# A change to a kernel

A Trainium2 kernel in raw Bass. Each change is traced through the code before it is run; then its result is given, and at the end why.

## The inputs

From the reference program:

~~~python
D_MODEL = 1024
BATCH = 1
SEQ = 256
DEPTH = 2
GRID_W = 64
CTX_LEN = 256
N_MOD = 9
D_FF = 2816
EPS = 1e-6
ROPE_BASE = 10000.0
RET_WIDTH = D_MODEL // 2
RET_HEADS = 4
RET_HEAD_DIM = RET_WIDTH // RET_HEADS
RET_CHUNK = 128
S5_WIDTH = D_MODEL - RET_WIDTH
S5_GROUP = 16
S5_GROUPS = S5_WIDTH // S5_GROUP
S5_STATE = 64
S5_DT_MIN = 0.001
S5_DT_MAX = 0.1
AB_IN_WIDTH = 4 * RET_WIDTH + S5_WIDTH
NA_HEADS = 16
NA_HEAD_DIM = D_MODEL // NA_HEADS
NA_KH_MAX = 8
NA_KW = 16
NA_QBLOCK_W = 16
NA_KSPAN_W = 2 * NA_KW
NEG_INF = -1e30
kernel_name = "hybrid_retention_s5_natten_macaron_dit"
~~~

The reference program's inputs, by name, type and shape:

~~~text
x: float32 [1, 256, 1024]
c: float32 [1, 1024]
ctx: float32 [1, 256, 1024]
c_ctx: float32 [1024]
w_mod: float32 [2, 1024, 9216]
b_mod: float32 [2, 9216]
norm_g: float32 [2, 3, 1024]
ffn_w1: float32 [2, 2, 1024, 5632]
ffn_w2: float32 [2, 2, 2816, 1024]
w_in_ab: float32 [1, 1024, 2560]
w_out_ab: float32 [1, 1024, 1024]
ret_decay_logit: float32 [1, 2, 4]
s5_lam_re: float32 [1, 2, 32, 64]
s5_lam_im: float32 [1, 2, 32, 64]
s5_log_dt: float32 [1, 2, 32]
s5_b_re: float32 [1, 2, 32, 64, 16]
s5_b_im: float32 [1, 2, 32, 64, 16]
s5_c_re: float32 [1, 2, 32, 16, 64]
s5_c_im: float32 [1, 2, 32, 16, 64]
s5_d: float32 [1, 512]
s5_glu_w: float32 [1, 512, 512]
s5_glu_b: float32 [1, 512]
na_w_qkv: float32 [1, 1024, 3072]
na_w_o: float32 [1, 1024, 1024]
na_rpb: float32 [1, 16, 15, 31]
final_g: float32 [1024]
~~~

## The kernel

This version passes the check below. Parts that the changes do not touch are left out, as marked.

~~~python
from contextlib import ExitStack
import numpy as np
import concourse.bass as bass
from concourse import mybir
F32 = mybir.dt.float32
F32R = mybir.dt.float32r
ALU = mybir.AluOpType
ACT = mybir.ActivationFunctionType
AX = mybir.AxisListType
P = 128
D = 1024
KT = D // P
NCTX = 256
NLAT = 256
T = NCTX + NLAT
HALVES = ((0, 0, NCTX), (1, NCTX, T))
# ... lines 17 to 19 left out
GRID_W = 64
NH = 16
# ... lines 22 to 24 left out
CHUNKS = N_MOD * KT
# ... lines 26 to 57 left out
TWO_PI = float(np.nextafter(np.float32(2 * np.pi), np.float32(0)))
# ... lines 59 to 139 left out
def program(nc, i, out):
    with ExitStack() as ctx:
        def sem(name):
            return ctx.enter_context(nc.semaphore(name))
# ... lines 144 to 154 left out
        a_hi = sbuf("a_hi", [P, KT, T], F32R)
        a_lo = sbuf("a_lo", [P, KT, T], F32R)
# ... lines 157 to 165 left out
        modv = sbuf("modv", [P, 2 * CHUNKS, 2])
        mod_acc = sbuf("mod_acc", [P, 2, 2, 2])
        gain = sbuf("gain", [P, 2, KT])
# ... lines 169 to 171 left out
        scaled = sbuf("scaled", [P, 2, T])
        normed = sbuf("normed", [P, 2, T])
# ... lines 174 to 178 left out
        ps_mod, ps_sum = bank[2], bank[3]
# ... lines 180 to 210 left out
                    b_raw = sbuf("b_raw", [P, 2, 32, 16], F32, prep)
                    bt = sbuf("bt", [P, 4, 512], F32, prep)
                cp = sbuf("cp", [P, 2, 2, 2, 10, 32], F32, s5)
                skip = sbuf("skip", [32, 16, 32], F32, s5)
                pows = sbuf("pows", [P, 2, 32, 4], F32, s5)
                wpows = sbuf("wpows", [P, 2, 32, 4], F32, s5)
                r4 = sbuf("r4", [P, 32], F32, s5)
                turns = sbuf("turns", [P, 32], F32, s5)
            with ExitStack() as ret:
                decay = sbuf("decay", [P, 3, 2, 512], F32, ret)
                sig = sbuf("sig", [P, 4, T], F32, ret)
                hstd = sbuf("hstd", [P, 16], F32, ret)
                hrstd = sbuf("hrstd", [P, 16], F32, ret)
                sbuf("gap", [P, 5632 - 3072 - 2048 - 32], F32, ret)
                gs = sbuf("gs", [P, 4, T], F32, ret)
                scores = sbuf("scores", [P, 4, T], F32, ret)
                cross = sbuf("cross", [P, 3, 512], F32, ret)
        heads = us[:].rearrange("p (m q) j -> p m (q j)", m=4)
        y = cond[:].rearrange("p v (a j) -> p (v a) j", a=2)
        pt = stat[:, 0:1024].rearrange("p (n c) -> p n c", c=32)
        kint = bt[:, 0, 0:32].bitcast(mybir.dt.int32)
        with ExitStack() as na:
            q_t = sbuf("q_t", [P, KT, NLAT], F32, na)
            k_t = sbuf("k_t", [P, KT, T], F32, na)
            v_tok = sbuf("v_tok", [P, 4, D], F32, na)
            prob_t = sbuf("prob_t", [P, 4, T], F32, na)
            negmax = sbuf("negmax", [P, UNITS], F32, na)
            rowsum = sbuf("rowsum", [P, UNITS], F32, na)
            recip = sbuf("recip", [P, UNITS], F32, na)
            bias = sbuf("bias", [P, NH, 6, GRID_W], F32, na)
        const_in, columns_in, h_in, cond_in = sem("const_in"), sem("columns_in"), sem("h_in"), sem("cond_in")
        set_done = sem("set_done")
        cond_ready = sem("cond_ready")
        w_in = [sem("w_in0"), sem("w_in1")]
        hi_ready, lo_ready = sem("hi_ready"), sem("lo_ready")
        pe_done = sem("pe_done")
        ps_free = [sem("ps_free0"), sem("ps_free1")]
        mod_in = [sem("mod_in0"), sem("mod_in1")]
        start_in = [sem(f"start_in{n}") for n in range(FIRST_UNITS // 2)]
        scale_in = [sem(f"scale_in{n}") for n in range(4)]
        start_product, start_copied, start_turned = sem("start_product"), sem("start_copied"), sem("start_turned")
        mod_summed, mod_ready = sem("mod_summed"), sem("mod_ready")
        sil_ready, g_split = sem("sil_ready"), sem("g_split")
        sq_ready, sq_summed = sem("sq_ready"), sem("sq_summed")
        total_ready, std_ready = sem("total_ready"), sem("std_ready")
# ... lines 256 to 262 stand in the diff
            "rows", "loads", "skip", "act", "tanh", "sin", "b", "pads", "us_act", "wprod", "w", "cprod", "c", "present",
            "ang", "magic", "frac", "abs", "tables", "turned", "vt", "v", "kmm", "k", "rot", "z", "rates", "scan",
            "back", "x", "y", "gelu")}
        ret_sem = {n: sem("ret_" + n) for n in (
            "loads", "gam_in", "qk", "swapped", "rope", "gam", "exp1", "slope", "least", "cross", "exp2", "mask", "s", "p", "o",
            "osq", "kept", "gated", "sum", "std", "rstd", "spread", "mixed", "cast", "mix", "y_split", "ymix")}
        na_sem = {n: sem("na_" + n) for n in (
            "bias", "masked", "s", "added", "max", "exp", "recip", "scaled", "turned", "copied", "o",
            "hi", "mix")}
        out_stored = sem("out_stored")
        NORM_OF = (0, 2, 3, 5)
        FFN_T0 = (0, 0, 0, NCTX)
        NORM_T0 = (0, 0, 0, 0, 0, NCTX, NCTX)
        AFTER_NORM = ("ffn0.up0", "s5_in", "ffn1.up0", "ffn2.up0", "na_k", "ffn3.up0")
        def width(segment):
            if "down" in segment:
                return BLOCKS[int(segment[-1])] * P
            return 4 * 256 if segment == "glu" else 2048
        def g_base(segment):
            return 22 * int(segment[3]) + (BLOCKS[0] if segment.endswith("1") else 0)
        def segment_of(n):
            for s in ORDER:
                if BASE[s] <= n < BASE[s] + SIZE[s]:
                    return s
            return None
        def halves(t0):
            return [x for x in HALVES if x[1] >= t0]
        def col(norm, which):
            return (norm // 3) * N_MOD * KT + (3 * (norm % 3) + which) * KT
        NORM_BESIDE = {"ffn0.down1": 1, "ab_out": 2, "ffn1.down1": 3, "ffn2.down1": 4, "na_out": 5, "ffn3.down1": 6}
        def norm_first(norm):
            return 0 if norm == 0 else (KT - 1 if "down" in last_h_tile(norm) else KT - 2)
        def last_h_tile(norm):
            return {1: "ffn0.down1", 2: "ab_out", 3: "ffn1.down1", 4: "ffn2.down1", 5: "na_out", 6: "ffn3.down1"}[norm]
        vt = sq[:].rearrange("p s (n j) -> p s n j", n=4)
        rot = scaled[:].rearrange("p n (d r j) -> p n d r j", d=2, r=2)
        back = normed[:].rearrange("p n (d r j) -> p n d r j", d=2, r=2)
        zs = sq_acc[:].rearrange("p (d r j) -> p d r j", d=2, r=2)
        lgam = pt[:, 31, 0:8]
        log_rates = cond_k[:].rearrange("p k v -> p (k v)")
        lg = [pt[:, 31, 8 * n:8 * n + 8] for n in range(1, 4)] + [log_rates[:, 0:8], log_rates[:, 8:16], columns[:, C_COND:C_COND + 8]]
# ... lines 304 to 309 stand in the diff
        block = ctx.enter_context(nc.Block())
        def early(value, n):
            return isinstance(value, int) and value < n
        def mod_at(segment, it, slot):
            first, per, begin, count = MOD_BESIDE.get(segment, (0, 0, 0, 0))
            if slot >= per or early(it, begin):
                return None
            if begin + count < SIZE[segment] // 2 and not early(it, begin + count):
                return None
            return first + per * (it - begin) + slot if begin else first + per * it + slot
        score_bank = [ps_all[:, 0:2, :], banks[:, 2:4, :]]
        PAIRS = UNITS // 2
        def pair_of(j):
            return j // 2, j % 2, 2 * (j % 2)
        def q_(name):
            return pt[:, STATE.index(name), :]
        def c_products(engine, b, to, x):
            qd = slice(4 * b, 4 * b + 4)
            for n, (p, z) in enumerate(x):
                c = c_in[:, p, qd, :].rearrange("p c (a k) -> p c a k", a=1).broadcast_to([P, 4, 4, 16])
                l = pows[:, z, qd, :].rearrange("p c (n a) -> p c n a", a=1).broadcast_to([P, 4, 4, 16])
                ins = engine.tensor_tensor(to[n].rearrange("p (c n k) -> p c n k", c=4, n=4), c, l, ALU.mult)
            return ins
        def c_combine(engine, b, ri, of, op):
            for g in range(2):
                at = slice(64 * g, 64 * g + 64)
                ins = engine.tensor_tensor(cp[at, b % 2, :, ri, 1:9, 16 * g:16 * g + 16],
                                           of[0][at].rearrange("p (q n k) -> p q n k", q=2, n=8),
                                           of[1][at].rearrange("p (q n k) -> p q n k", q=2, n=8), op)
            return ins
        def table(x, pair):
            b, ql = pair // 2, pair % 2
            return x[:, b % 2, 2 * ql:2 * ql + 2, :].rearrange("p d (a j) -> p d a j", a=1).broadcast_to([P, 2, 2, P])
        def mixer_loads(sp, segment):
            if segment == "ffn0.down0":
                sp.dma_start(pt[:, 0:3, :].rearrange("p a c -> p (a c)"), i["s5_rows"]).then_inc(s5_sem["rows"], 16)
                sp.dma_start(lgam, i["decay"]).then_inc(ret_sem["gam_in"], 16)
            if segment == "ret_in":
                sp.wait_ge(pe_done, BASE["s5_in"])
                sp.dma_start(lag[:], i["lags"]).then_inc(ret_sem["loads"], 16)
                sp.wait_ge(s5_sem["b"], 2)
                sp.dma_start(skip[:].rearrange("p q c -> p (q c)"), i["s5_skip"]).then_inc(s5_sem["skip"], 16)
            if segment == "ffn1.up0":
                sp.wait_ge(ret_sem["ymix"], 4)
                sp.dma_start(cond[:].rearrange("p v c -> p (v c)"), i["cond"]).then_inc(cond_in, 16)
            if segment in BIAS_BESIDE:
                sp.wait_ge(pe_done, BASE["na_k"])
                n = 8 * BIAS_BESIDE.index(segment)
                sp.dma_start(bias[:, n:n + 8].rearrange("p h r c -> p (h r c)"), i["na_bias"][:, n * 384:(n + 8) * 384]
                             ).then_inc(na_sem["bias"], 16)
# ... lines 360 to 417 left out
        def _(act):
# ... lines 419 to 423 left out
            def up(segment):
                t0 = FFN_T0[int(segment[3])]
                opens = segment in AFTER_NORM
                def finish(it, slot):
# ... lines 428 to 431 left out
                    nc.scalar.activation(g, gated[:, slot, t0:T], ACT.Copy).then_inc(g_hi_ready, 1)
# ... lines 433 to 470 left out
                        split_hi(BASE[segment] + t + 1, width(segment), 1 - slot)
                    elif nxt:
                        split_hi(BASE[segment] + t + 1, width(nxt), 0)
                    if k_norm and not first:
                        if "down" in segment:
                            square(k_norm, t - 1, 1 - slot)
                        else:
                            for m in range(2):
                                square(k_norm, 2 * t - 2 + m, m)
                if segment == "ffn0.down1":
                    for t in range(tiles):
                        step(t, t % 2, t == 0)
                        prepare(t)
                elif "down" in segment:
                    step(0, 0, True)
                    step(1, 1)
                    with act.Fori(1, tiles // 2 - 1) as it:
                        for slot in range(2):
                            step(2 * it + slot, slot)
                    step(tiles - 2, 0)
                    step(tiles - 1, 1)
                else:
                    for t in range(tiles):
                        step(t, t % 2, t == 0)
            def norm(k_norm):
                t0 = NORM_T0[k_norm]
                c0 = t0 // P
                nc.scalar.activation(warm[:], eps[:], ACT.Sqrt)
                for k in range(norm_first(k_norm), KT):
                    square(k_norm, k, k % 2)
                act.wait_ge(total_ready, k_norm + 1)
                nc.scalar.activation(std[:, c0:], total[:, c0:], ACT.Sqrt, bias=eps[:, 0:1]).then_inc(std_ready, 1)
                if k_norm == 6:
                    return
                n = BASE[AFTER_NORM[k_norm]] + 1
                if k_norm == 0:
                    act.wait_ge(start_product, 1)
                    for m in range(2):
                        ins = nc.scalar.activation(start_row[:, 512 * m:512 * m + 512], bank[m][0:2, :], ACT.Copy)
                    ins.then_inc(start_copied, 1)
                    act.wait_ge(w_in[0], 16)
                    nc.scalar.activation(w_hi[:, 0, :], w_raw[:, 0, :], ACT.Copy).then_inc(hi_ready, 1)
                else:
                    split_hi(n, 2048, 1)
                act.wait_ge(gain_ready, k_norm + 1)
# ... lines 516 to 528 stand in the diff
                S = s5_sem
                if t == 0:
                    act.wait_ge(S["act"], 1)
                    nc.scalar.activation(q_("t"), q_("r"), ACT.Tanh, scale=0.5).then_inc(S["tanh"], 1)
                if t == 1:
                    act.wait_ge(S["act"], 2)
                    nc.scalar.activation(q_("t"), q_("a"), ACT.Tanh, scale=0.5).then_inc(S["tanh"], 1)
                    nc.scalar.activation(q_("sin"), q_("u"), ACT.Sin, scale=TWO_PI).then_inc(S["sin"], 1)
                    nc.scalar.activation(q_("shalf"), q_("u"), ACT.Sin, scale=TWO_PI / 2).then_inc(S["sin"], 1)
                if t == 2:
                    act.wait_ge(ret_sem["gam"], 1)
                    nc.scalar.activation(lg[1], lg[0], ACT.Exp, scale=-1.0).then_inc(ret_sem["exp1"], 1)
                if t == 3:
                    act.wait_ge(ret_sem["exp1"], 1)
                    nc.scalar.activation(lg[2], lg[1], ACT.Ln, bias=ones[:, 0:1]).then_inc(ret_sem["exp1"], 1)
            def mixer0():
                S, R = s5_sem, ret_sem
                base = BASE["ret_in"]
                norm(1)
                for j in range(2):
                    if j:
                        split_hi(BASE["s5_in"] + j + 1, 2048, 1 - j)
                    act.wait_ge(pe_done, BASE["s5_in"] + j + 1)
                    for q in range(0, 2):
                        for s in range(4):
                            ins = nc.scalar.activation(
                                us[32 * s:32 * s + 32, 8 * j + q:8 * j + q + 5:4, :],
                                ps[j][32 * q:32 * q + 32, :, s::4], ACT.Copy)
                    ins.then_inc(S["us_act"], 1)
                def evacuate(j):
                    n = base + j
                    act.wait_ge(pe_done, n + 1)
                    p = ps[j % 2]
                    if j < 4:
                        nc.scalar.activation(qk[:, 2 * j:2 * j + 2, :], p[:, :, :], ACT.Copy).then_inc(R["qk"], 1)
                    elif j < 6:
                        nc.scalar.activation(vtok[:, :, (j - 4) * 256:(j - 3) * 256],
                                             p.rearrange("p a (b c) -> p (a b) c", b=2), ACT.Copy).then_inc(ps_free[j % 2], 1)
                    else:
                        nc.scalar.activation(gs[:, 2 * j - 12:2 * j - 10, :], p[:, :, :], ACT.Silu).then_inc(ps_free[j % 2], 1)
                def angles(b):
                    if b >= 2:
                        act.wait_ge(S["x"], 2 * b - 2)
                    for c in range(4):
                        ins = nc.scalar.activation(tsin[:, b % 2, c, :], const[:, C_STEP:C_STEP + P],
                                                   ACT.Copy, scale=turns[:, 4 * b + c:4 * b + c + 1])
                    ins.then_inc(S["ang"], 1)
                    act.wait_ge(S["ang"], b + 1)
                    nc.scalar.activation(tcos[:, b % 2], tsin[:, b % 2], ACT.Identity, bias=magic[:, 0:1]).then_inc(S["magic"], 1)
                def present_outputs(b):
# ... lines 579 to 581 left out
                    for ri in range(2):
                        for g in range(2):
                            at = slice(64 * g, 64 * g + 64)
                            ins = nc.scalar.activation(cp[at, b % 2, :, ri, 0::9, 16 * g:16 * g + 16],
                                                       c_in[at, ri, 4 * b:4 * b + 4, :].rearrange("p (q d) k -> p q d k", d=2),
                                                       ACT.Copy, scale=1.0 if ri == 0 else -1.0)
                    ins.then_inc(S["present"], 1)
                def scan_rates(pair):
                    if pair >= 2:
                        act.wait_ge(S["scan"], pair - 1)
                    for d in range(2):
                        ins = nc.scalar.activation(rates[:, pair % 2, d, :, 1:P],
                                                   ones[:, 1:P].rearrange("p (a j) -> p a j", a=1).broadcast_to([P, 2, P - 1]), ACT.Copy,
                                                   scale=r4[:, 2 * pair + d:2 * pair + d + 1])
                    ins.then_inc(S["rates"], 1)
                def sines(b):
# ... lines 598 to 600 left out
                    nc.scalar.activation(tsin[:, b % 2], tsin[:, b % 2], ACT.Sin, scale=-TWO_PI)
                    nc.scalar.activation(tcos[:, b % 2], tcos[:, b % 2], ACT.Sin, bias=half_pi[:, 0:1],
                                         scale=-TWO_PI).then_inc(S["tables"], 1)
# ... lines 604 to 607 left out
                def kernel_rows(pair):
# ... lines 609 to 612 left out
                    for s in range(4):
                        at = 224 * ql + 32 * (3 - s)
                        ins = nc.scalar.activation(kt[32 * s:32 * s + 32, b % 2, ql, :], ps_sum[0:32, at:at + P], ACT.Copy)
# ... lines 616 to 632 left out
                def slopes(hd):
# ... lines 634 to 636 left out
                    nc.scalar.activation(decay_of[hd][:, 0, :], lag[:], ACT.Copy, scale=lg[4][:, 4 + hd:5 + hd]).then_inc(R["slope"], 1)
                def exponentials(hd):
                    nc.scalar.activation(decay_of[hd][:, 1, :], lag[:], ACT.Exp, bias=lg[5][:, hd:hd + 1], scale=lg[3][:, hd:hd + 1])
                    nc.scalar.activation(cross_of[hd], lag[:], ACT.Exp, bias=lg[5][:, 4 + hd:5 + hd],
                                         scale=lg[4][:, 4 + hd:5 + hd]).then_inc(R["cross"], 1)
                    act.wait_ge(R["least"], hd + 1)
                    nc.scalar.activation(decay_of[hd][:, 0, :], decay_of[hd][:, 0, :], ACT.Exp).then_inc(R["exp2"], 1)
                def keep(hd):
                    act.wait_ge(R["o"], hd + 1)
                    nc.scalar.activation(hsq[hd], ps_sum[:], ACT.Square).then_inc(R["osq"], 1)
                    nc.scalar.activation(heads[:, hd, :], ps_sum[:], ACT.Copy).then_inc(R["kept"], 1)
                def sigmoids(j):
                    act.wait_ge(pe_done, BASE["glu"] + j + 1)
                    for m in range(2):
                        ins = nc.scalar.activation(sig[:, 2 * j + m, :], glu_to[j][m], ACT.Sigmoid,
                                                   bias=glu_b[:, 2 * j + m:2 * j + m + 1])
# ... lines 653 to 694 left out
                nc.scalar.activation(hstd[:], bank[1][:, 0:16], ACT.Sqrt, bias=eps[:, 0:1], scale=D / P).then_inc(R["std"], 1)
                for hd in range(4):
                    act.wait_ge(R["mixed"], hd + 1)
                    nc.scalar.activation(a_hi[:, 4 + hd, :], heads[:, hd, :], ACT.Copy).then_inc(R["cast"], 1)
                down("ab_out")
            def mixer1():
                N = na_sem
                norm(4)
                for segment in ("na_k", "na_q", "na_v"):
                    for j in range(4):
# ... lines 705 to 709 left out
                        for m in range(2):
                            if segment == "na_q":
                                ins = nc.scalar.activation(
                                    q_t[:, 2 * j + m, :].rearrange("p (r c) -> p r c", c=GRID_W),
                                    p[:, m, NCTX:T].rearrange("p (r c) -> p r c", c=GRID_W)[:, :, ::-1],
                                    ACT.Copy, scale=0.125)
# ... lines 716 to 721 left out
                def exps(j):
# ... lines 723 to 726 left out
                    for n in range(2):
                        u = 2 * j + n
                        nc.scalar.activation(prob[at + n], score_bank[j % 2][:, n], ACT.Exp, bias=negmax[:, u:u + 1],
# ... lines 730 to 736 left out
                def high(tile):
                    act.wait_ge(N["o"], 4 * tile + 4)
                    nc.scalar.activation(
                        a_hi[:, tile, NCTX:T].rearrange("p (r c) -> p r c", c=GRID_W),
# ... lines 741 to 767 left out
        def _(dve):
            chain = [0]
            def link(ins):
                chain[0] += 1
                ins.then_inc(dve_chain, 1)
                dve.wait_ge(dve_chain, chain[0])
            def split_lo(n, size, slot):
                dve.wait_ge(hi_ready, n + 1)
                nc.vector.tensor_tensor(w_lo[:, slot, 0:size], w_raw[:, slot, 0:size],
                                        w_hi[:, slot, 0:size].bitcast(F32), ALU.subtract).then_inc(lo_ready, 1)
            def mod_unit(u, raw, junk, acc, between=None):
                done = 4 * u if early(u, FIRST_UNITS // 2) else 4 * (u - FIRST_UNITS // 2)
                for n in range(4):
# ... lines 781 to 785 left out
                    nc.vector.scalar_tensor_tensor(junk[:, v], raw[:, c], 1.0, cond[:, v], ALU.mult, ALU.mult,
# ... lines 787 to 789 left out
                nc.vector.tensor_tensor(modv[:, at, :], mod_acc[:, acc],
                                        bias_mod[:, at].rearrange("p (m a) -> p m a", a=1).broadcast_to([P, 2, 2]),
                                        ALU.add).then_inc(mod_ready, 1)
# ... lines 793 to 800 left out
            def up(segment):
                t0 = FFN_T0[int(segment[3])]
                opens = segment in AFTER_NORM
                def gating(it, slot):
                    dve.wait_ge(sil_ready, g_base(segment) + 2 * it + slot + 1)
                    nc.vector.tensor_tensor(gated[:, slot, t0:T], sil[:, slot, t0:T], ps[slot][:, 1, t0:T],
                                            ALU.mult).then_inc(ps_free[slot], 1)
                def low(j, slot):
                    dve.wait_ge(g_hi_ready, g_base(segment) + j + 1)
                    hi, lo = [x[:, bass.ds(j, 1), t0:T].rearrange("p a t -> p (a t)") for x in (g_hi, g_lo)]
                    nc.vector.tensor_tensor(lo, gated[:, slot, t0:T], hi.bitcast(F32), ALU.subtract).then_inc(g_split, 1)
# ... lines 812 to 833 left out
            def residual(n, slot, at, pair, t0, gated_by=gate):
                dve.wait_ge(pe_done, n + 1)
                for m in range(pair):
                    for half, b, e in halves(t0):
                        ins = nc.vector.scalar_tensor_tensor(
                            h[:, bass.ds(at + m, 1), b:e].rearrange("p a t -> p (a t)"),
                            ps[slot][:, m, b:e], gated_by[:, half, bass.ds(at + m, 1)],
                            h[:, bass.ds(at + m, 1), b:e].rearrange("p a t -> p (a t)"), ALU.mult, ALU.add)
                ins.then_inc(ps_free[slot], 1)
            def down(segment):
                f, b = int(segment[3]), int(segment[-1])
                if b == 0:
                    dve.wait_ge(mod_ready, (col(NORM_OF[f], 2) + KT) // 2)
                    for v in range(2):
                        ins = nc.vector.tensor_scalar(gate[:, v, :], modv[:, col(NORM_OF[f], 2):col(NORM_OF[f], 2) + KT, v],
                                                      0.5, None, ALU.mult)
                    link(ins)
                nxt = segment_of(BASE[segment] + SIZE[segment])
                def body(it, last):
                    for slot in range(2):
                        n = BASE[segment] + 2 * it + slot
                        def between():
                            if not (last and slot):
                                split_lo(n + 1, width(segment), 1 - slot)
                            elif nxt:
                                split_lo(n + 1, width(nxt), 1 - slot)
                        mod_beside(segment, it, slot, between)
                        if segment == "ffn0.down1":
                            prepare(2 * it + slot)
                        residual(n, slot, 2 * it + slot, 1, FFN_T0[f])
                if segment == "ffn0.down1":
                    for it in range(SIZE[segment] // 2 - 1):
                        body(it, False)
                else:
                    with dve.Fori(0, SIZE[segment] // 2 - 1) as it:
                        body(it, False)
                body(SIZE[segment] // 2 - 1, True)
            def norm(k_norm):
                t0 = NORM_T0[k_norm]
                g = (k_norm // 3) * 24 + (k_norm % 3) * KT
                dve.wait_ge(mod_ready, (col(k_norm, 1) + KT) // 2)
                for v in range(2):
                    ins = nc.vector.scalar_tensor_tensor(gain[:, v, :], modv[:, col(k_norm, 1):col(k_norm, 1) + KT, v], 1.0,
                                                         gains[:, g:g + KT], ALU.add, ALU.mult)
                ins.then_inc(gain_ready, 1)
                dve.wait_ge(gain_ready, k_norm + 1)
# ... lines 880 to 898 stand in the diff
                        split_lo(BASE[AFTER_NORM[k_norm]] + 1, 2048, 1)
            def root_mean(k_norm):
                t0 = NORM_T0[k_norm]
                dve.wait_ge(sq_summed, KT * (k_norm + 1))
                parts = ps_sum[:, 0:4 * (3 if k_norm else KT)].rearrange("p (n t) -> p t n", t=4)
                nc.vector.tensor_reduce(total[:, t0 // P:], parts[:, t0 // P:], AX.X, ALU.add).then_inc(total_ready, 1)
                dve.wait_ge(std_ready, k_norm + 1)
                nc.vector.reciprocal(rstd[:, t0 // P:], std[:, t0 // P:]).then_inc(rstd_ready, 1)
            def prepare(tile):
                S = s5_sem
                mul, add, sub = ALU.mult, ALU.add, ALU.subtract
                def tt(o, a, b, op):
                    link(nc.vector.tensor_tensor(q_(o), q_(a), q_(b), op))
                def ts(o, a, s1, op1, s2=None, op2=ALU.bypass):
                    if s2 is None:
                        link(nc.vector.tensor_scalar(q_(o), q_(a), s1, None, op1))
                    else:
                        link(nc.vector.tensor_scalar(q_(o), q_(a), s1, s2, op1, op2))
                def nearest(o, a):
                    ts(o, a, MAGIC, ALU.add)
                    ts(o, o, MAGIC, ALU.subtract)
                def power(n, a, b):
                    tt("x0", f"l{a}r", f"l{b}r", mul)
                    tt("x1", f"l{a}i", f"l{b}i", mul)
                    tt(f"l{n}r", "x0", "x1", sub)
                    tt("x0", f"l{a}r", f"l{b}i", mul)
                    tt("x1", f"l{a}i", f"l{b}r", mul)
                    tt(f"l{n}i", "x0", "x1", add)
                b4 = [bt[:, n, :].rearrange("p (c k) -> p c k", k=16) for n in range(4)]
                if tile == 0:
                    dve.wait_ge(S["rows"], 16)
                    ts("k", "ldt", float(1 / np.log(2)), mul)
                    ts("k", "k", -127.0, ALU.max, 128.0, ALU.min)
                    nearest("k", "k")
                    ts("x0", "k", -LN2_HI, mul)
                    tt("r", "ldt", "x0", add)
                    ts("x0", "k", -LN2_LO, mul)
                    tt("r", "r", "x0", add)
                    nc.vector.tensor_scalar(q_("r"), q_("r"), -1.0, 1.0, ALU.max, ALU.min).then_inc(S["act"], 1)
                    ts("k", "k", 127.0, add, float(2 ** 23), mul)
                    link(nc.vector.tensor_copy(kint, q_("k")))
                    ts("lre", "lre", -1e-4, ALU.min)
                if tile == 1:
                    dve.wait_ge(S["tanh"], 1)
                    ts("x0", "t", 1.0, add)
                    ts("x1", "t", -1.0, mul, 1.0, add)
                    link(nc.vector.reciprocal(q_("x1"), q_("x1")))
                    tt("x0", "x0", "x1", mul)
                    link(nc.vector.tensor_tensor(q_("dt"), q_("x0"), kint.bitcast(F32), mul))
# ... lines 948 to 953 left out
                    link(nc.vector.tensor_scalar(lg[2], lgam, -1.0, None, mul))
                    nc.vector.tensor_tensor(lg[0], lgam, lg[2], ALU.max).then_inc(ret_sem["gam"], 1)
                if tile == 2:
                    dve.wait_ge(S["tanh"], 2)
                    dve.wait_ge(S["sin"], 2)
                    ts("x1", "t", -1.0, mul, 1.0, add)
                    link(nc.vector.reciprocal(q_("x1"), q_("x1")))
                    tt("em1", "t", "x1", mul)
                    ts("em1", "em1", 2.0, mul)
                    ts("rad", "em1", 1.0, add)
                    tt("cm1", "shalf", "shalf", mul)
                    ts("cm1", "cm1", -2.0, mul)
                    ts("cos", "cm1", 1.0, add)
                    tt("nre", "em1", "cos", mul)
                    tt("nre", "nre", "cm1", add)
                    tt("l1i", "rad", "sin", mul)
                    tt("l1r", "rad", "cos", mul)
                if tile == 3:
                    tt("x0", "lre", "lre", mul)
                    tt("x1", "lim", "lim", mul)
                    tt("x0", "x0", "x1", add)
                    link(nc.vector.reciprocal(q_("x0"), q_("x0")))
                    tt("x1", "nre", "lre", mul)
                    tt("x2", "l1i", "lim", mul)
                    tt("x1", "x1", "x2", add)
# ... lines 979 to 983 left out
                if tile == 4:
# ... lines 985 to 987 left out
                    link(nc.vector.tensor_scalar(lg[0], lgam, 0.0, None, ALU.min))
                    link(nc.vector.tensor_tensor(lg[3], lg[0], lg[2], sub))
                    nc.vector.tensor_scalar(lg[4], lg[3], -1.0, None, mul)
                    nc.vector.tensor_scalar(lg[5], lg[3], 256.0, None, mul).then_inc(ret_sem["gam"], 1)
                if tile == 5:
                    power(4, 2, 2)
                    tt("x0", "rad", "rad", mul)
                    link(nc.vector.tensor_tensor(r4[:], q_("x0"), q_("x0"), mul))
                    nc.vector.memset(q_("l0r"), 1.0)
                    link(nc.vector.memset(q_("l0i"), 0.0))
# ... lines 998 to 1006 left out
                if tile == 6:
# ... lines 1008 to 1012 left out
                    link(nc.vector.tensor_tensor(b4[3], b_raw[:, 1], w2[0], mul))
                if tile == 7:
# ... lines 1015 to 1018 left out
                    nc.vector.tensor_tensor(b_in[:, 1], b4[2], b4[3], add).then_inc(S["b"], 1)
            def mixer0():
                S, R = s5_sem, ret_sem
                mul, add, sub = ALU.mult, ALU.add, ALU.subtract
# ... lines 1023 to 1035 left out
                def build_w(b):
# ... lines 1037 to 1044 left out
                    for n, (x, z) in enumerate(((0, 0), (1, 1), (0, 1), (1, 0))):
                        ins = nc.vector.tensor_tensor(o[n], bs[x], ls[z], mul)
# ... lines 1047 to 1050 left out
                    for ri, op in ((0, sub), (1, add)):
                        for g in range(2):
                            at = slice(64 * g, 64 * g + 64)
                            ins = nc.vector.tensor_tensor(wb[at, :, ri, :, 16 * g:16 * g + 16],
                                                          o[2 * ri][at], o[2 * ri + 1][at], op)
                    ins.then_inc(S["w"], 1)
                def build_c(b):
# ... lines 1058 to 1063 left out
                    c_combine(nc.vector, b, 0, to[:2], add)
# ... lines 1065 to 1069 left out
                def rotate(pair):
# ... lines 1071 to 1077 left out
                    nc.vector.tensor_tensor(rot[:, 0, :, 0, :], rot[:, 0, :, 0, :], rot[:, 1, :, 0, :], add)
# ... lines 1079 to 1083 left out
                    nc.vector.tensor_tensor_scan(sq_acc[:], rates[:, slot].rearrange("p d r j -> p (d r j)"), scaled[:, 0],
                                                 0.0, mul, add).then_inc(S["scan"], 1)
                def turn_back(pair):
# ... lines 1087 to 1094 left out
                    for ri, op in ((0, sub), (1, add)):
                        ins = nc.vector.tensor_tensor(xs[:, pair % 2, :, ri, 1:P + 1], back[:, 0, :, ri, :], back[:, 1, :, ri, :], op)
                    ins.then_inc(S["x"], 1)
                def rope(j):
                    for m in range(2):
                        n = 2 * j + m
                        x, p = qk[:, n, NCTX:T], ps[j % 2][:, m, 0:NLAT]
                        dve.wait_ge(R["swapped"], n + 1)
                        nc.vector.tensor_tensor(p, p, const[:, C_SIN:C_SIN + NLAT], mul)
                        link(nc.vector.tensor_tensor(x, x, const[:, C_COS:C_COS + NLAT], mul))
                        nc.vector.tensor_tensor(x, x, p, add).then_inc(R["rope"] if m == 0 else ps_free[j % 2], 1)
# ... lines 1106 to 1124 left out
                def mask(hd):
# ... lines 1126 to 1130 left out
                    nc.vector.tensor_tensor(d[:, 1, :], d[:, 1, :], cross_of[hd], add)
                    dve.wait_ge(R["exp2"], hd + 1)
                    for t in range(2):
                        at = d[:, 0, 384 * t:384 * t + P]
                        ins = nc.vector.tensor_tensor(at, at, const[:, C_IDENT:C_IDENT + P], add)
# ... lines 1136 to 1150 left out
                def y_mix(j):
                    dve.wait_ge(ps_free[j], (BASE["glu"] + j) // 2 + 1)
                    for m in (2 * j, 2 * j + 1):
                        link(nc.vector.tensor_tensor(y[:, m, :], y[:, m, :], sig[:, m, :], mul))
                        link(nc.vector.tensor_copy(a_hi[:, m, :], y[:, m, :]))
                        nc.vector.tensor_tensor(a_lo[:, m, :], y[:, m, :], a_hi[:, m, :].bitcast(F32), sub).then_inc(R["ymix"], 1)
# ... lines 1157 to 1160 left out
                for m in range(4):
                    ins = nc.vector.tensor_copy(a_hi[:, 4 + m, :], y[:, m, :])
                link(ins)
                for m in range(4):
                    ins = nc.vector.tensor_tensor(a_lo[:, 4 + m, :], y[:, m, :], a_hi[:, 4 + m, :].bitcast(F32), sub)
# ... lines 1166 to 1185 left out
                for hd in range(5):
# ... lines 1187 to 1189 left out
                    if hd:
                        dve.wait_ge(R["cast"], hd)
                        nc.vector.tensor_tensor(a_lo[:, 3 + hd, :], heads[:, hd - 1, :], a_hi[:, 3 + hd, :].bitcast(F32),
                                                sub).then_inc(R["mix"], 1)
                pair_down("ab_out", 1, 0)
            def pair_down(segment, k_norm, t0):
                nxt = segment_of(BASE[segment] + SIZE[segment])
                dve.wait_ge(mod_ready, (col(k_norm, 2) + KT) // 2)
                for v in range(2):
                    ins = nc.vector.tensor_copy(gate[:, v, :], modv[:, col(k_norm, 2):col(k_norm, 2) + KT, v])
                link(ins)
# ... lines 1201 to 1208 left out
            def mixer1():
                N = na_sem
                norm(4)
                b = bias[:].rearrange("p h r c -> p (h r) c")
                window = const[:, C_WINDOW:C_WINDOW + GRID_W].rearrange("p (a c) -> p a c", a=1).broadcast_to([P, 24, GRID_W])
                for x in range(12):
                    if x:
                        split_lo(BASE["na_k"] + x + 1, 2048, (x + 1) % 2)
                    if x >= 8:
                        if x == 8:
                            dve.wait_ge(N["bias"], 32)
                        at = slice(24 * x - 192, 24 * x - 168)
                        nc.vector.tensor_tensor(b[:, at], b[:, at], window, ALU.min).then_inc(N["masked"], 1)
                def maxima(j):
                    tile, s, at = pair_of(j)
                    dve.wait_ge(N["s"], 2 * j + 2)
                    local = score_bank[j % 2][:, :, NCTX:T]
                    nc.vector.tensor_tensor(local, local, bias[:, 2 * tile:2 * tile + 2, 2 - 2 * s:6 - 2 * s, :].rearrange("p h r c -> p h (r c)"),
                                            ALU.add).then_inc(N["added"], 1)
# ... lines 1228 to 1230 left out
                def scale_probs(j):
# ... lines 1232 to 1235 left out
                    for n in range(2):
                        nc.vector.tensor_scalar(prob[at + n], prob[at + n], recip[:, 2 * j + n:2 * j + n + 1], None,
                                                ALU.mult).then_inc(N["scaled"], 1)
                def low(tile):
                    dve.wait_ge(N["hi"], tile + 1)
                    nc.vector.tensor_tensor(
                        a_lo[:, tile, NCTX:T].rearrange("p (r c) -> p r c", c=GRID_W),
                        bank[tile % 2][:, 0:NLAT].rearrange("p (r c) -> p r c", c=GRID_W)[:, :, ::-1],
                        a_hi[:, tile, NCTX:T].bitcast(F32).rearrange("p (r c) -> p r c", c=GRID_W),
                        ALU.subtract).then_inc(N["mix"], 1)
# ... lines 1246 to 1257 left out
                pair_down("na_out", 4, NCTX)
# ... lines 1259 to 1269 left out
            nc.vector.tensor_tensor(modv[:, KT:2 * KT, :], ps_mod[:, 0:2 * KT].rearrange("p (m v) -> p m v", v=2),
                                    bias_mod[:, KT:2 * KT].rearrange("p (m a) -> p m a", a=1).broadcast_to([P, KT, 2]),
                                    ALU.add).then_inc(mod_ready, FIRST_UNITS // 2)
# ... lines 1273 to 1284 left out
            for k in range(KT):
                nc.vector.scalar_tensor_tensor(out_t[:, k, :], h[:, k, NCTX:T], gains[:, 48 + k:49 + k],
                                               ps_sum[:, NCTX:T], ALU.mult, ALU.mult).then_inc(final_ready, 1)
        @block.gpsimd
        def _(pool):
            def add_squares(k_norm):
                t0 = NORM_T0[k_norm]
                pool.wait_ge(sq_summed, KT * k_norm)
                for k in range(1, KT - 2):
# ... lines 1294 to 1296 left out
                    nc.gpsimd.tensor_tensor(sq_acc[:, t0:T], sq[:, 0, t0:T] if k == 1 else sq_acc[:, t0:T],
                                            sq[:, k % 2, t0:T], ALU.add).then_inc(sq_summed, 2 if k == 1 else 1)
# ... lines 1299 to 1320 left out
        def _(pe):
# ... lines 1322 to 1329 left out
            def up(segment):
                t0 = FFN_T0[int(segment[3])]
                def body(it):
                    for slot in range(2):
# ... lines 1334 to 1336 left out
                        for k in range(KT):
                            for m in range(2):
                                mm = three(ps[slot][:, m, t0:T], [x[:, k, m] for x in w],
                                           (a_hi[:, k, t0:T], a_lo[:, k, t0:T]), k == 0, k == KT - 1)
# ... lines 1341 to 1362 left out
            def norm(k_norm):
                t0 = NORM_T0[k_norm]
                blocks = range(t0 // P, T // P)
                def sums(src, n):
                    for t in blocks:
                        mm = pe.matmul(ps_sum[:, 4 * n + t:4 * n + t + 1], src[:, t * P:(t + 1) * P], mean_c[:],
# ... lines 1369 to 1380 left out
            def spread(k_norm):
                pe.wait_ge(rstd_ready, k_norm + 1)
                for t in range(NORM_T0[k_norm] // P, T // P):
                    mm = pe.matmul(ps_sum[:, t * P:(t + 1) * P], rstd[:, t:t + 1].broadcast_to([P, P]),
                                   const[:, C_IDENT:C_IDENT + P], start=True, stop=True)
                mm.then_inc(rstd_spread, 1)
            def opening(k_norm):
# ... lines 1388 to 1391 left out
                for slot, k in order:
# ... lines 1393 to 1396 left out
                    if slot == 0:
                        pe.wait_ge(a_hi_ready, KT * k_norm + k + 1)
                    w = [x[:, slot].rearrange("p (k h f) -> p k h f", k=KT, h=2) for x in (w_hi, w_lo)]
                    for m in range(2):
                        lo = (lambda: pe.wait_ge(a_ready, KT * k_norm + k + 1)) if slot == 0 and m == 0 else None
                        mm = three(ps[slot][:, m, t0:T], [x[:, k, m] for x in w],
                                   (a_hi[:, k, t0:T], a_lo[:, k, t0:T]), k == 0, k == KT - 1, lo)
                    if k == KT - 1:
                        mm.then_inc(pe_done, 1)
            def mixer0():
                S, R = s5_sem, ret_sem
# ... lines 1408 to 1414 left out
                def input_tile(j, part):
# ... lines 1416 to 1419 left out
                    if j in (4, 5):
                        w = [x[:, slot].rearrange("p (k f) -> p k f", k=KT) for x in (w_hi, w_lo)]
                        for t in ((0, 1, 2), (3,))[part]:
                            o = ps[slot][:, t // 2, (t % 2) * 256:(t % 2) * 256 + 256]
                            for k in range(KT):
                                mm = three(o, [x[:, k, t * P:(t + 1) * P] for x in (a_hi, a_lo)], [x[:, k] for x in w],
                                           k == 0, k == KT - 1)
                    else:
                        w = [x[:, slot].rearrange("p (k m f) -> p k m f", k=KT, m=2) for x in (w_hi, w_lo)]
                        for k in ((0, 1, 2, 3, 4, 5), (6, 7))[part]:
                            for m in range(2):
                                mm = three(ps[slot][:, m, :], [x[:, k, m] for x in w], (a_hi[:, k, :], a_lo[:, k, :]),
# ... lines 1432 to 1434 left out
                def swaps(j):
                    pe.wait_ge(R["qk"], j + 1)
                    for m in range(2):
                        pe.matmul(ps[j % 2][:, m, 0:NLAT], const[:, C_SWAP:C_SWAP + P], qk[:, 2 * j + m, NCTX:T],
# ... lines 1439 to 1454 left out
                def kernel_products(pair):
# ... lines 1456 to 1464 left out
                    for ri in range(2):
                        pe.matmul(ps_sum[0:32, at:at + 96], bwd[ri], state_rows(c[ri][:, 6:9]), start=(ri == 0), stop=(ri == 1))
                    pe.matmul(ps_sum[0:32, at + 96:at + 224], fwd[0], state_rows(c[0][:, 0:4]), start=True, stop=False)
                    pe.matmul(ps_sum[0:32, at + 96:at + 224], fwd[1], state_rows(c[1][:, 0:4]), start=False, stop=False)
                    for ri in range(2):
                        pe.matmul(ps_sum[0:32, at + 96:at + 128], bwd[ri], c[ri][:, 9, :], start=False, stop=False)
                    pe.matmul(ps_sum[0:32, at + 96:at + 128], const[0:32, C_IDENT:C_IDENT + 32], skip[:, pair, :],
# ... lines 1472 to 1505 left out
                def head_out(hd):
# ... lines 1507 to 1509 left out
                    for t in (0, 2, 3, 1):
                        b = 0 if t < 2 else 256
                        mm = pe.matmul(ps_sum[:, b:512], vtok[:, t, hd * P:(hd + 1) * P], scores[:, t, b:512],
# ... lines 1513 to 1529 left out
                def glu_tile(j):
# ... lines 1531 to 1533 left out
                    for k in range(4):
                        for m in range(2):
                            mm = three(glu_to[j][m], [x[:, k, m] for x in w], (a_hi[:, 4 + k, :], a_lo[:, 4 + k, :]),
                                       k == 0, k == 3)
                    mm.then_inc(pe_done, 1)
                def out_tile(j, ks):
# ... lines 1540 to 1543 left out
                    for k in ks:
# ... lines 1545 to 1548 left out
                        for m in range(2):
                            mm = three(ps[j][:, m, :], [x[:, k, m] for x in w], (a_hi[:, (k + 4) % 8, :], a_lo[:, (k + 4) % 8, :]),
# ... lines 1551 to 1603 left out
            def pair_tile_from(segment, j):
# ... lines 1605 to 1608 left out
                for k in range(KT):
                    for m in range(2):
                        mm = three(ps[slot][:, m, :], [x[:, k, m] for x in w], (a_hi[:, (k + 4) % 8, :], a_lo[:, (k + 4) % 8, :]),
                                   k == 0, k == KT - 1)
                mm.then_inc(pe_done, 1)
            def pair_tile(segment, j, K, at, before=None, t0=0, lat=False):
# ... lines 1615 to 1618 left out
                for k in range(K):
                    if before:
                        before(k)
                    for m in range(2):
                        mm = three(ps[slot][:, m, t0:T], [x[:, k, m] for x in w],
                                   (a_hi[:, at + k, t0:T], a_lo[:, at + k, t0:T]), k == 0, k == K - 1)
                mm.then_inc(pe_done, 1)
            def value_tile(segment, j):
# ... lines 1627 to 1630 left out
                for t in range(4):
                    o = ps[slot][:, t // 2, (t % 2) * 256:(t % 2) * 256 + 256]
                    for k in range(KT):
                        mm = three(o, [x[:, k, t * P:(t + 1) * P] for x in (a_hi, a_lo)], [x[:, k] for x in w],
                                   k == 0, k == KT - 1)
                mm.then_inc(pe_done, 1)
            def mixer1():
# ... lines 1638 to 1643 left out
                for j in range(4):
                    pair_tile("na_q", j, 8, 0, None, NCTX)
# ... lines 1646 to 1657 left out
                def turn_probs(j):
# ... lines 1659 to 1661 left out
                    for n in range(2):
                        pe.wait_ge(N["scaled"], 2 * j + n + 1)
# ... lines 1664 to 1688 left out
                for j in range(4):
                    pair_tile("na_out", j, 8, 0, lambda k: pe.wait_ge(N["mix"], k + 1) if j == 0 else None, NCTX)
# ... lines 1691 to 1735 left out
~~~

## The check

Each version is built for the chip and then run in the instruction-level simulator with its race detector on. The run must end, and the outputs must be finite and agree with the reference within bounds. A version can fail by a data race, a semaphore race, a deadlock, NaN or inf, wrong values, a read of memory that it has not written, or a refusal by the build. The simulator fills memory that was never written with NaN and refuses most reads of bytes that still belong to an earlier tile.

## Change 1, to the kernel above

~~~diff
--- before.py
+++ after.py
@@ -256,7 +256,7 @@
         rstd_ready, rstd_spread = sem("rstd_ready"), sem("rstd_spread")
         scaled_ready, a_hi_ready = sem("scaled_ready"), sem("a_hi_ready")
         a_ready, gain_ready = sem("a_ready"), sem("gain_ready")
-        g_hi_ready, normed_lat = sem("g_hi_ready"), sem("normed_lat")
+        g_hi_ready = sem("g_hi_ready")
         dve_chain = sem("dve_chain")
         final_ready = sem("final_ready")
         s5_sem = {n: sem("s5_" + n) for n in (
@@ -304,6 +304,7 @@
         prob = [scaled[:, 0], scaled[:, 1], normed[:, 0], normed[:, 1]]
         decay_of = [sq[:]] + [decay[:, n] for n in range(3)]
         cross_of = [prod[:, 0:512]] + [cross[:, n] for n in range(3)]
+        ahead = [scaled[:, 0], scaled[:, 1], normed[:, 0], normed[:, 1]]
         hsq = [sq[:, 0], sq[:, 1], normed[:, 0], normed[:, 1]]
         spread_to = [bank[2], bank[0], bank[3], bank[1]]
         xs = stat[:].rearrange("p (n d r x) -> p n d r x", n=2, d=2, r=2)
@@ -516,13 +517,9 @@
                 for k in range(KT):
                     act.wait_ge(scaled_ready, KT * k_norm + k + 1)
                     for half, b, e in halves(t0):
-                        ins = nc.scalar.activation(a_hi[:, k, b:e], scaled[:, k % 2, b:e], ACT.Identity,
-                                                   bias=modv[:, col(k_norm, 0) + k, half:half + 1],
-                                                   scale=gain[:, half, k:k + 1])
+                        ins = nc.scalar.activation(a_hi[:, k, b:e], ahead[k % 4][:, b:e], ACT.Identity,
+                                                   bias=modv[:, col(k_norm, 0) + k, half:half + 1])
                     ins.then_inc(a_hi_ready, 1)
-                    nc.scalar.activation(normed[:, k % 2, NCTX:T], scaled[:, k % 2, NCTX:T], ACT.Identity,
-                                         bias=modv[:, col(k_norm, 0) + k, 1:2],
-                                         scale=gain[:, 1, k:k + 1]).then_inc(normed_lat, 1)
                     if k_norm == 0 and k == 1:
                         split_hi(n, 2048, 1)
             def prepare(t):
@@ -880,19 +877,22 @@
                 if k_norm:
                     root_mean(k_norm)
                 def scale(k):
-                    nc.vector.tensor_tensor(scaled[:, k % 2, t0:T], h[:, k, t0:T], ps_sum[:, t0:T],
-                                            ALU.mult).then_inc(scaled_ready, 1)
+                    if k >= 4:
+                        dve.wait_ge(a_ready, KT * k_norm + k - 3)
+                    for half, b, e in halves(t0):
+                        ins = nc.vector.scalar_tensor_tensor(ahead[k % 4][:, b:e], h[:, k, b:e], gain[:, half, k:k + 1],
+                                                             ps_sum[:, b:e], ALU.mult, ALU.mult)
+                    ins.then_inc(scaled_ready, 1)
                 dve.wait_ge(rstd_spread, k_norm + 1)
                 scale(0)
                 scale(1)
                 for k in range(KT):
-                    dve.wait_ge(scaled_ready, KT * k_norm + min(k + 2, KT))
-                    if t0 == 0:
-                        link(nc.vector.tensor_scalar(normed[:, k % 2, 0:NCTX], scaled[:, k % 2, 0:NCTX], gain[:, 0, k:k + 1],
-                                                     modv[:, col(k_norm, 0) + k, 0:1], ALU.mult, ALU.add))
-                    dve.wait_ge(normed_lat, KT * k_norm + k + 1)
-                    nc.vector.tensor_tensor(a_lo[:, k, t0:T], normed[:, k % 2, t0:T], a_hi[:, k, t0:T].bitcast(F32),
-                                            ALU.subtract).then_inc(a_ready, 1)
+                    dve.wait_ge(a_hi_ready, KT * k_norm + k + 1)
+                    for half, b, e in halves(t0):
+                        ins = nc.vector.scalar_tensor_tensor(a_lo[:, k, b:e], ahead[k % 4][:, b:e],
+                                                             modv[:, col(k_norm, 0) + k, half:half + 1],
+                                                             a_hi[:, k, b:e].bitcast(F32), ALU.add, ALU.subtract)
+                    ins.then_inc(a_ready, 1)
                     if k < KT - 2:
                         scale(k + 2)
                     if k == 1:
~~~

### Trace

1. Hunks in order.
   - Hunk 1 drops the semaphore `normed_lat`.
   - Hunk 2 adds the list `ahead`: four [P, 512] views, `scaled[:, 0]`, `scaled[:, 1]`, `normed[:, 0]`, `normed[:, 1]`. No new memory.
   - Hunk 3 (ScalarE): `a_hi` is made from `ahead[k % 4]` with a bias only. The second activation, into `normed` with `normed_lat`, goes.
   - Hunk 4 (VectorE): `scale(k)` now writes `h * gain * ps_sum` by halves into `ahead[k % 4]`, and waits on `a_ready` from k = 4. The low part is one instruction per half: `(ahead + shift) - a_hi`, behind `a_hi_ready`.

2. Arithmetic. Before, the value was `scaled*gain + modv`, with `scaled = h*ps_sum`. Now `scalar_tensor_tensor(out, in0, scalar, in1, op0, op1)`, in the same argument order as `residual` uses, gives `(h * gain) * rstd`. ScalarE then adds the bias, with default scale 1, and rounds into F32R. VectorE computes `(ahead + shift) - a_hi`. The two products are associated differently, which changes only the last bits, and hi + lo still restores the fp32 value. `gain[:, half, k:k+1]` uses the index order of its writer `gain[:, v, :]`. `modv[:, col(k_norm, 0) + k, half:half + 1]` is the operand the old code used as bias. Values agree.

3. Coverage of halves. For `t0 = 0`, `halves` yields (0, 0, 256) and (1, 256, 512); for `t0 = 256` (norm 5), only (1, 256, 512). Writes and reads of `ahead` use the same list, so no column is read unwritten: norm 5 touches only 256:512 in all three instructions.

4. Operand legality. `scale` has inputs `h` (SBUF) and `ps_sum` (PSUM), scalar in SBUF, output in SBUF. The Trainium skill's PSUM page allows a VectorE instruction at most one PSUM tensor input, and here there is one. The low part has two SBUF inputs, both starting at partition 0, so the differing-quadrant hang of the VectorE page does not arise. The [P, 1] pointer scalars are fp32. The output `a_lo` is F32R, 4 bytes, as before.

5. First trips of norm 0 (KT = 8). VectorE passes `rstd_spread >= 1`, then issues scale(0) to `scaled[0]` and scale(1) to `scaled[1]`; `scaled_ready` goes to 2. ScalarE at k = 0 waits `scaled_ready >= 1`, writes `a_hi[:, 0]` and sets `a_hi_ready` to 1. VectorE at k = 0 waits `a_hi_ready >= 1`, subtracts, and sets `a_ready` to 1, then issues scale(2) to `normed[0]`. Is VectorE reading its own write of `ahead[0]` without a semaphore, the stale read that the VectorE page warns of? No: `act.wait_ge(scaled_ready, ...)` precedes the increment of `a_hi_ready` that VectorE waits on, so the completed write is ordered through ScalarE. The removed wait on `scaled_ready` is thereby covered.

6. Slot reuse. scale(k + 2) is issued in trip k. At k = 2, scale(4) overwrites `scaled[0]`: it waits `a_ready >= 4 - 3 = 1`, so a_lo(0), the last VectorE reader, is complete. ScalarE's read for k = 0 finished before `a_hi_ready` reached 1, passed in trip 0. At k = 5, scale(7) overwrites `normed[1]` and waits `a_ready >= 4`, so a_lo(3) is done; trip 5 has already issued a_lo(5). Slots 6 and 7 replace 2 and 3, and trips 6 and 7 issue no scale. For norm 1 the thresholds are 8 + k - 3, matching eight increments per norm. Reuse is ordered both ways.

7. Could the new wait hang? scale(4) needs a_lo(0), issued two trips before; every awaited `a_ready` increment sits earlier in the same queue. `a_hi_ready` for k needs only scale(k), issued at trip k - 2 or in front of the loop. At k = 1 the `split_lo` needs `hi_ready` from ScalarE's `split_hi`, which for norm 0 follows its k = 1 trip; that needs scale(1), already issued. For the other norms the split stands before the loop. No cycle.

8. Completion marks. Only the last half carries the increment of `scaled_ready`, `a_hi_ready` and `a_ready`. The PSUM page calls the ScalarE and VectorE queues strict FIFO, and the mark sits on the later instruction of the same queue. One engine increments each of these semaphores, in order, so no other increment can meet a wait.

9. `gain` and `modv`. VectorE now reads the half 1 column of `gain` too; it waits `gain_ready >= k_norm + 1` after the write. ScalarE keeps a harmless wait. `modv` column group 0 lies below group 1, whose `mod_ready` count VectorE waits for at norm entry; ScalarE is behind `gain_ready`. Norm 0's opening lines are partly left out, but the shift columns were read by the same engines at the same places before.

10. Who else holds `scaled` and `normed` when a norm starts? VectorE now writes `normed[:, :, 256:512]`, which ScalarE wrote before. In mixer 0, `hsq[2:4]` is written by ScalarE and read by TensorE; in mixer 1, `prob` is written by ScalarE, rescaled by VectorE and read by `turn_probs` on TensorE. Norms 2 and 5 write only after `rstd_spread`, which TensorE increments after those earlier matmuls in its in-order matmul stream, and the ScalarE writes precede the waits those reads took. So the accesses are ordered ahead of scale(2). Norm 5 is the sharpest case, as VectorE formerly wrote no `normed` there; the same wait covers it.

11. Who writes them after a norm? `rot`, `back` and the scan are VectorE writes behind a_lo(4) to a_lo(7) in its own queue. `exps(0)` on ScalarE writes `prob[0]`, and the wait that would order it after a_lo is left out; the printed `N["added"]`, reached only by VectorE after the norm, and the QK matmuls behind `a_ready` both lie on its path, since scores need the normed input. Old a_lo reads of `normed` by VectorE relied on the same path, and the new reads of `scaled` end earlier, at a_lo(5). GpSimd lines are left out and give no printed conflict.

12. `ps_sum` lifetime: scale(7) is still issued at trip 5, before `a_ready` reaches its seventh count. The next TensorE user of that bank follows a full set of inputs, as the opening waits `a_ready` up to k + 1 = 8. Does removing `normed_lat` strand a wait? The printed waiter, `dve.wait_ge(normed_lat, ...)`, goes together with its increment, and no other printed line names it.

13. Weighing. No printed line gives an unordered access, an uncovered column or a wait without an increment. The riskiest new access is scale(k) overwriting `ahead[k % 4]` while ScalarE or VectorE may still read it; `dve.wait_ge(a_ready, KT * k_norm + k - 3)` closes it, with the earlier `a_hi_ready` wait for ScalarE. The forecast is that the version passes, with residual doubt only over hidden users of `normed`.

Verdict before the run: it passes the check (chance of passing: 90 in 100).

### Result

The version passed the check. It also gave the right result on a Trainium2 chip.

## Why change 1 passed

A near version failed with a data race:

~~~text
RaceCondition: Single-core race (core 0)
WRITE(scaled) without proper synchronization with prior op READ(scaled) which is DVE instruction #34, but this WRITE is only synchronized with DVE instructions through #31.
Prior Instruction I-2993 : DVE TensorScalarPtr wait:S[a_hi_ready]>=1 out=[dt.float32r@a_lo_set:[[4096, 128], [1, 256]]] in=[dt.float32@scaled_set:[[1024, 128], [1, 256]], dt.float32@modv_set:[[288, 128], [1, 1]], dt.float32@a_hi_set:[[4096, 128], [1, 256]]] op0=AluOpType.add reverse0=False op1=AluOpType.subtract reverse1=False apply_transpose=False is_tensor_scalar_addr=False is_scalar_tensor_tensor=True is_tensor_tensor_scan=False negate_second_output=False 
[cut]
~~~

From that version to this one (the hunks that bear on the fault; one other is left out):

~~~diff
--- before.py
+++ after.py
@@ -305,4 +305,5 @@
         decay_of = [sq[:]] + [decay[:, n] for n in range(3)]
         cross_of = [prod[:, 0:512]] + [cross[:, n] for n in range(3)]
+        ahead = [scaled[:, 0], scaled[:, 1], normed[:, 0], normed[:, 1]]
         hsq = [sq[:, 0], sq[:, 1], normed[:, 0], normed[:, 1]]
         spread_to = [bank[2], bank[0], bank[3], bank[1]]
@@ -517,5 +518,5 @@
                     act.wait_ge(scaled_ready, KT * k_norm + k + 1)
                     for half, b, e in halves(t0):
-                        ins = nc.scalar.activation(a_hi[:, k, b:e], scaled[:, k % 2, b:e], ACT.Identity,
+                        ins = nc.scalar.activation(a_hi[:, k, b:e], ahead[k % 4][:, b:e], ACT.Identity,
                                                    bias=modv[:, col(k_norm, 0) + k, half:half + 1])
                     ins.then_inc(a_hi_ready, 1)
@@ -877,6 +878,8 @@
                     root_mean(k_norm)
                 def scale(k):
+                    if k >= 4:
+                        dve.wait_ge(a_ready, KT * k_norm + k - 3)
                     for half, b, e in halves(t0):
-                        ins = nc.vector.scalar_tensor_tensor(scaled[:, k % 2, b:e], h[:, k, b:e], gain[:, half, k:k + 1],
+                        ins = nc.vector.scalar_tensor_tensor(ahead[k % 4][:, b:e], h[:, k, b:e], gain[:, half, k:k + 1],
                                                              ps_sum[:, b:e], ALU.mult, ALU.mult)
                     ins.then_inc(scaled_ready, 1)
@@ -887,5 +890,5 @@
                     dve.wait_ge(a_hi_ready, KT * k_norm + k + 1)
                     for half, b, e in halves(t0):
-                        ins = nc.vector.scalar_tensor_tensor(a_lo[:, k, b:e], scaled[:, k % 2, b:e],
+                        ins = nc.vector.scalar_tensor_tensor(a_lo[:, k, b:e], ahead[k % 4][:, b:e],
                                                              modv[:, col(k_norm, 0) + k, half:half + 1],
                                                              a_hi[:, k, b:e].bitcast(F32), ALU.add, ALU.subtract)
~~~

The place most likely to break is slot reuse: `scale(k + 2)` overwrites a slot that an earlier low-part instruction has read on the same VectorE queue. The change gives four slots through `ahead[k % 4]` and puts `dve.wait_ge(a_ready, KT * k_norm + k - 3)` in front of every `scale(k)` with k >= 4. `scale(4)` takes `scaled[:, 0]` back only after `a_ready` reaches 1, so a_lo(0) has completed; `scale(7)` waits for 4.

The near version used `scaled[:, k % 2, b:e]` with no such wait. There `scale(2)` in trip 0 wrote slot 0 directly behind a_lo(0). The message fits that pair, though its printed part does not identify the writing instruction: prior `I-2993`, `wait:S[a_hi_ready]>=1`, reading `scaled` into `a_lo`, and a later write of `scaled` synchronized only through DVE instruction #31, while the read is #34. The rule, from the message and the code, is that queue order on VectorE does not order a write behind an earlier read; a wait or an explicit drain must. In the kernel before the change, a_lo read `normed`; inside the norm, `scaled` was read on VectorE only by the linked `tensor_scalar`, whose `dve.wait_ge(dve_chain, chain[0])` covered it. Whether the near version goes wrong on a chip: not run.

The trace in hindsight. Step 6 decided it: the `a_ready` wait with 1 at k = 4 and 4 at k = 7. Step 11 is false in two points. It counts the scan among the writers of `scaled` and `normed`, but `tensor_tensor_scan` writes `sq_acc` and reads `scaled[:, 0]`. It also lets `rot` and `back` rest on their place behind a_lo "in its own queue", which by the message's rule does not order a write behind a read; a completion wait or an explicit drain must stand between them, and the step names none. Step 9 is false where it says that the shift columns "were read by the same engines at the same places before": VectorE read only the column of half 0, so its read of the half 1 column is new. Step 12 says `scale(7)` is issued "before `a_ready` reaches its seventh count"; it is issued in trip 5 after a_lo(5), so only a_lo(0) to a_lo(5), one instruction per half each, precede it in that norm: true. Step 11 says the new reads of `scaled` "end earlier, at a_lo(5)": right, since k = 4 and 5 use `scaled`. Step 10's "VectorE formerly wrote no `normed` there" holds for norm 5, as `t0` is 256. Steps 9, 10 and 11 lean on left-out lines; the pass settles their doubts for the simulator, and the chip run gave the right result.

To carry over. When a change makes one VectorE instruction read a rotating slot that a later VectorE instruction overwrites, look for a completion wait between them, and count its threshold for the first and last reuse.
